# A change to a kernel

A Trainium2 kernel in raw Bass. Each change is traced through the code before it is run; then its result is given, and at the end why.

## The inputs

From the reference program:

~~~python
D_MODEL = 1024
BATCH = 1
SEQ = 1024
DEPTH = 2
CHUNK = 64
N_MIXERS = 3
HEAD_DIM = 64
ROPE_THETA = 10000.0
NORM_EPS = 1e-6
SWA_HEADS = D_MODEL // HEAD_DIM
SWA_KV_HEADS = SWA_HEADS // 8
SWA_GROUP = SWA_HEADS // SWA_KV_HEADS
SWA_WINDOW = 128
SWA_WINDOW_CHUNKS = SWA_WINDOW // CHUNK
SWA_KEYS = SWA_WINDOW_CHUNKS * CHUNK
SWA_Q_WIDTH = SWA_HEADS * HEAD_DIM
SWA_KV_WIDTH = SWA_KV_HEADS * HEAD_DIM
GMLP_BLOCK = 128
GMLP_WIDTH = 2 * D_MODEL
GMLP_GROUPS = 8
GMLP_GROUP_WIDTH = GMLP_WIDTH // GMLP_GROUPS
SB_HEADS = D_MODEL // HEAD_DIM
SB_BLOCK = 128
MLP_HIDDEN = 4 * D_MODEL
N_SWA_LAYERS = (DEPTH + N_MIXERS - 1) // N_MIXERS
N_GMLP_LAYERS = (DEPTH + N_MIXERS - 2) // N_MIXERS
N_SB_LAYERS = (DEPTH + N_MIXERS - 3) // N_MIXERS
MAX_POS_OFFSET = 4096
kernel_name = 'hybrid_chunk_causal_swa_gmlp_stickbreaking_trunk'
~~~

The reference program's inputs, by name, type and shape:

~~~text
x: float32 [1, 1024, 1024]
c: float32 [1, 1024]
positions: int32 [1, 1024]
norm1_gain: float32 [2, 1024]
norm2_gain: float32 [2, 1024]
mod_w: float32 [2, 1024, 6144]
mod_b: float32 [2, 6144]
swa_w_qkv: float32 [1, 1024, 1280]
swa_q_gain: float32 [1, 64]
swa_k_gain: float32 [1, 64]
swa_sinks: float32 [1, 16]
swa_w_o: float32 [1, 1024, 1024]
gmlp_w_uv: float32 [1, 1024, 4096]
gmlp_v_gain: float32 [1, 2048]
gmlp_w_s: float32 [1, 8, 128, 128]
gmlp_s_bias: float32 [1, 8, 128]
gmlp_w_o: float32 [1, 2048, 1024]
sb_w_qkv: float32 [0, 1024, 3072]
sb_w_o: float32 [0, 1024, 1024]
mlp_w1: float32 [2, 1024, 4096]
mlp_w2: float32 [2, 4096, 1024]
~~~

## The kernel

This version passes the check below. Parts that the changes do not touch are left out, as marked.

~~~python
import concourse.bass as bass
from concourse import mybir
from contextlib import ExitStack
D = 1024
S = 1024
P = 128
KC = D // P
HALF = 512
HEADS, KV, HD = 16, 2, 64
GROUP = HEADS // KV
CHUNK = 64
NCH = S // CHUNK
PAD = CHUNK
HIDDEN = 4 * D
MLP_GROUPS = HIDDEN // D
GWIDTH = 2 * D
VCH = GWIDTH // P
EPS = 1e-6
MAGIC = 12582912.0
TWO_PI_1 = 6.28125
TWO_PI_2 = 0.0019350051879882812
TWO_PI_3 = 3.019915981956753e-07
PI = 3.1415925
TWO_PI = 6.283185307179586
LAG = 3
U_Q, U_K, U_V = 0, KC, KC + 1
U_WO = KC + 2
U_MLP = [U_WO + KC, 0]
U_GV = U_MLP[0] + 2 * KC * MLP_GROUPS
U_GU = U_GV + VCH
U_MLP[1] = U_GU + 2 * 2 * KC
UNITS = U_MLP[1] + 2 * KC * MLP_GROUPS
SHIFT1, SCALE1, GATE1, SHIFT2, SCALE2, GATE2 = range(6)
PARTS = 12
def build(nc, x_in, c_in, pos_in, weights, mod_w, cols, mats, ws_in, bias_in, q_dram, v_dram, out):
    f32, f32r, i32 = mybir.dt.float32, mybir.dt.float32r, mybir.dt.int32
    ALU = mybir.AluOpType
    ACT = mybir.ActivationFunctionType
    X = mybir.AxisListType.X
    ctx = ExitStack()
    with ctx:
        def sb(name, shape, dt=f32, where=ctx):
            return where.enter_context(nc.sbuf_tensor(name, shape, dt))
        def sem(name):
            return ctx.enter_context(nc.semaphore(name))
# ... lines 46 to 49 left out
        ident = sb("ident", [P, P])
        ones = sb("ones", [P, P])
        colt = sb("colt", [P, cols.shape[1]])
        mod = sb("mod", [P, PARTS, KC])
        amp = sb("amp", [P, 4, KC])
        cond = sb("cond", [P, 3, KC])
        vmean = sb("vmean", [P, KC, 2])
        vscale = sb("vscale", [P, 2, KC])
        root = sb("root", [P, 4 * KC])
        inv = sb("inv", [P, 4 * KC])
        sink8 = sb("sink8", [P, 2 * 4])
        with ExitStack() as first:
            mod_first = sb("mod_first", [P, 2 * KC, S], where=first)
        h_hi = sb("h_hi", [P, KC, S], f32r)
        h_lo = sb("h_lo", [P, KC, S], f32r)
# ... lines 65 to 67 left out
            v_s = sb("v_s", [P, NCH, P], f32, attn)
# ... lines 69 to 89 left out
            bias = sb("bias", [P, 4, P], f32, gu)
            vf = sb("vf", [P, 2, KC, P], f32, gu)
            u_t = sb("u_t", [P, S], f32, gu)
        mod_acc = sb("mod_acc", [P, S])
        tmp = sb("tmp", [P, 2, S])
        mod_t = sb("mod_t", [P, 2, S])
        sumsq = mod_t[:, 1, :]
        pp = [ctx.enter_context(nc.psum_tensor(f"pp{i}", [P, S], f32)) for i in range(4)]
        ngain = lambda n: colt[:, KC * n:KC * n + KC]
        mod_b = lambda part: colt[:, 4 * KC + KC * part:4 * KC + KC * part + KC]
# ... lines 100 to 111 left out
        c_ld, const_in = sem("c_ld"), sem("const_in")
# ... lines 113 to 119 left out
        mf_used = sem("mf_used")
        mod_mm, mod_done = sem("mod_mm"), sem("mod_done")
        sq_done, ss_done = sem("sq_done"), sem("ss_done")
        ss_mm, sd_done, rs_done = sem("ss_mm"), sem("sd_done"), sem("rs_done")
        rb_done, bc_done = sem("rb_done"), sem("bc_done")
        t_done, nh_done, h_done = sem("t_done"), sem("nh_done"), sem("h_done")
# ... lines 126 to 130 left out
        v_tr, v_cp = sem("v_tr"), sem("v_cp")
# ... lines 132 to 140 left out
        ws_ld, wsz = sem("ws_ld"), sem("wsz")
        sp_mm, t_mul, t_hi = sem("sp_mm"), sem("t_mul"), sem("t_hi")
        late_in = [sem("late_in0"), sem("late_in1")]
        acc_zero = sem("acc_zero")
        sink8_done = sem("sink8_done")
        saved = sem("saved")
        H_N = 2 * KC
        X_WO, X_MLP, X_G = 0, [KC, 7 * KC], 5 * KC
        HID_MLP = [2, 2 + KC * MLP_GROUPS + VCH]
        HID_G = 2 + KC * MLP_GROUPS
        RING_MLP, RING_GV = 2 * KC, 2 * KC + KC * MLP_GROUPS
        def static(*v):
            return all(isinstance(i, int) for i in v)
        block = ctx.enter_context(nc.Block())
        @block.sync
        def _(sp):
            sp.dma_start(cond[:, 0, :], c_in).then_inc(c_ld, 16)
            sp.dma_start(colt[:, :], cols).then_inc(const_in, 16)
            sp.dma_start(ones[:, :], mats[:, 1, :]).then_inc(const_in, 16)
            sp.dma_start(ident[:, :], mats[:, 0, :]).then_inc(const_in, 16)
            sp.dma_start(qa[:, 0, :].bitcast(i32), pos_in).then_inc(pos_s, 16)
            for i in range(4):
                sp.dma_start(x[:, 2 * i:2 * i + 2, :], x_in[:, 2 * i:2 * i + 2, :]).then_inc(x_ld[i], 16)
            for q in range(2 * KC):
                if q == KC:
                    for s in range(2):
                        sp.dma_start(w_raw[:, s, :, :], weights[s]).then_inc(raw_in[s], 16)
                sp.dma_start(mod_first[:, q, :], mod_w[q]).then_inc(mf_in[q], 16)
            def load_block(pair, s):
                sp.wait_ge(lo_done, pair * 2 + (s - 1))
                sp.dma_start(w_raw[:, s, :, :], weights[pair * 2 + s]).then_inc(raw_in[s], 16)
            def save_q(j):
                sp.wait_ge(q_roped, j + 1)
                for i in range(4):
                    head = 4 * (j % 2) + i
                    for part, src in ((0, oa), (1, ob)):
                        sp.dma_start(q_dram[:, j // 2, 32 * part:32 * part + 32, head, :].rearrange("n d t -> d n t"),
                                     src[32 * i:32 * i + 32, j % 2, :].rearrange("d (n t) -> d n t", t=CHUNK)).then_inc(q_out, 16)
# ... lines 179 to 188 left out
            def load_q(t, n, g):
                if not static(t) or t >= 2:
                    sp.wait_ge(sc_mm, t - 1)
                sp.dma_start(qf[:, g, :], q_dram[n, g]).then_inc(qf_in[g], 16)
# ... lines 193 to 207 left out
        def _(pool):
            def split_lo(pair, s):
                pool.wait_ge(hi_done, pair * 2 + (s + 1))
                nc.gpsimd.tensor_tensor(out=w_lo[:, s, :, :], in0=w_raw[:, s, :, :],
                                        in1=w_hi[:, s, :, :].bitcast(f32), op=ALU.subtract).then_inc(lo_done, 1)
# ... lines 213 to 218 left out
            def normalise(t, g):
                pool.wait_ge(p_sum, t + 1)
                nc.gpsimd.tensor_tensor(out=pr[:, g, :, 0:P], in0=pr[:, g, :, 0:P],
                                        in1=small[:, g, 3, :].unsqueeze(2).to_broadcast([P, 4, P]),
                                        op=ALU.mult).then_inc(p_norm, 1)
            with pool.Fori(0, NCH) as n:
                for g in range(KV):
# ... lines 226 to 230 left out
        def _(act):
            def split_hi(pair, s):
                act.wait_ge(raw_in[s], pair * 16 + 16)
                if not static(pair) or pair:
                    act.wait_ge(gemm, pair * 2 + (s - 1))
                nc.scalar.activation(w_hi[:, s, :, :], w_raw[:, s, :, :], ACT.Copy).then_inc(hi_done, 1)
            def load_mod(q, slot):
                if not static(q) or q >= 2:
                    act.wait_ge(mt_used, q - 1)
                late = 0 if static(q) and q < RING_MLP else 2 * KC
                act.dma_start(mod_t[:, slot, :], mod_w[q + (2 * KC + late)]).then_inc(mt_in[slot], 16)
            def square(k, s):
                nc.scalar.activation(tmp[:, s, :], x[:, bass.ds(k, 1), :].rearrange("p a s -> p (a s)"),
                                     ACT.Square).then_inc(sq_done, 1)
            def norm(n):
                act.wait_ge(ss_mm, n + 1)
                nc.scalar.activation(root[:, 0:KC], pp[2][:, 0:KC], ACT.Sqrt, bias=eps, scale=1.0 / D).then_inc(sd_done, 1)
                act.wait_ge(rs_done, n + 1)
                nc.scalar.activation(tmp[:, 1, :].rearrange("p (b m) -> p b m", m=P),
                                     inv[:, 0:KC].unsqueeze(2).to_broadcast([P, KC, P]), ACT.Copy).then_inc(rb_done, 1)
                act.wait_ge(mod_done, 3 * n + 2)
                with act.Fori(0, KC) as k:
                    for half in range(2):
                        cs = slice(HALF * half, HALF * half + HALF)
                        act.wait_ge(t_done, k * 2 + (H_N * n + half + 1))
                        nc.scalar.activation(h_hi[:, bass.ds(k, 1), cs].rearrange("p a s -> p (a s)"), pp[3][:, cs],
                                             ACT.Identity, bias=mod[:, 3 * n, bass.ds(k, 1)]).then_inc(nh_done, 1)
            act.wait_ge(c_ld, 16)
            nc.scalar.activation(cond[:, 1, :], cond[:, 0, :], ACT.Exp, scale=-1.0).then_inc(cexp, 1)
            for k in range(KC):
                if k % 2 == 0:
                    act.wait_ge(x_ld[k // 2], 16)
                if k >= 2:
                    act.wait_ge(ss_done, k - 1)
                square(k, k % 2)
            split_hi(0, 0)
            split_hi(0, 1)
            act.wait_ge(const_in, 48)
            norm(0)
            act.wait_ge(angle, 1)
            nc.scalar.activation(cos[:, :], cos[:, :], ACT.Sin).then_inc(trig, 1)
            nc.scalar.activation(sin[:, :], sin[:, :], ACT.Sin).then_inc(trig, 1)
            def head_roots(j, heads):
                act.wait_ge(q_ss, j + 1)
                nc.scalar.activation(root[:, 0:heads * KC], pp[2][:, 0:heads * KC], ACT.Sqrt,
                                     bias=eps, scale=1.0 / HD).then_inc(q_sd, 1)
                act.wait_ge(q_rc, j + 1)
                spread = tmp[:, 1, :].rearrange("p (b r h d) -> p b r h d", b=KC, h=heads, d=HD // 2)
                for r in range(4 // heads):
                    ins = nc.scalar.activation(spread[:, :, r, :, :],
                                               inv[:, 0:heads * KC].rearrange("p (b h) -> p b h", h=heads)
                                               .unsqueeze(3).to_broadcast([P, KC, heads, HD // 2]), ACT.Copy)
                ins.then_inc(q_rb, 1)
            load_mod(0, 0)
            load_mod(1, 1)
            for j in range(4):
# ... lines 287 to 300 left out
                act.wait_ge(evac[0], j + 1)
                nc.scalar.activation(tmp[:, 0, :], qa[:, slot, :], ACT.Square).then_inc(q_sq, 1)
                act.wait_ge(evac[1], j + 1)
                nc.scalar.activation(tmp[:, 1, :], qb[:, slot, :], ACT.Square).then_inc(q_sq, 1)
                load_mod(4 * j + 3, 1) if j == 0 else load_mod(4 * j + 2, 0)
                head_roots(j, 4)
# ... lines 307 to 309 left out
            act.wait_ge(q_roped, 3)
            nc.scalar.activation(qa[:, 0, :], pp[0][:, :], ACT.Copy).then_inc(evac[0], 1)
            act.wait_ge(q_roped, 4)
            act.wait_ge(evac[0], U_K // 2 + 1)
            nc.scalar.activation(tmp[:, 0, :], qa[:, 0, :], ACT.Square).then_inc(q_sq, 1)
            split_hi(5, 0)
            head_roots(4, KV)
            act.wait_ge(k_normed, 1)
            act.dma_start(qb[0:64, 0, :], qa[64:128, 0, :]).then_inc(k_swap, 16)
            act.dma_start(qb[64:128, 0, :], qa[0:64, 0, :]).then_inc(k_swap, 16)
            act.wait_ge(gemm, U_V + 1)
            nc.scalar.activation(vt[:, PAD:], pp[1][:, :], ACT.Copy).then_inc(evac[1], 1)
            split_hi(5, 1)
            act.wait_ge(k_roped, 2)
            for g in range(KV):
                for part in range(2):
                    act.dma_start(kf[32 * part:32 * part + 32, g, PAD:],
                                  oa[64 * part + 32 * g:64 * part + 32 * g + 32, 0, :]).then_inc(kf_in, 16)
            for j in range(4):
                act.wait_ge(v_tr, j + 1)
                nc.scalar.activation(v_s[:, 4 * j:4 * j + 4, :],
                                     pp[3][:, 0:HALF].rearrange("p (n c) -> p n c", n=4), ACT.Copy).then_inc(v_cp, 1)
            def probs_copy(t, g):
                act.wait_ge(p_tr, t + 1)
                if not static(t) or t >= 2:
                    act.wait_ge(pv_mm, t - 1)
                nc.scalar.activation(pt[:, g, :], pp[1][:, HALF * g:HALF * g + HALF], ACT.Copy).then_inc(p_cp, 1)
            def out_high(t, n, g):
                act.wait_ge(pv_mm, t + 1)
                rows = slice(64 * g, 64 * g + 64)
                nc.scalar.activation(h_hi[rows, :, bass.ds(n * CHUNK, CHUNK)],
                                     pp[2][rows, HALF * g:HALF * g + HALF].rearrange("p (h t) -> p h t", t=CHUNK),
                                     ACT.Copy).then_inc(o_hi, 1)
            def exps(t, g):
                act.wait_ge(p_sub, t + 1)
                nc.scalar.activation(pr[:, g, :, :], pr[:, g, :, :], ACT.Exp, scale=HD ** -0.5).then_inc(p_exp, 1)
            def window(t, n, e):
                if not static(t) or t >= 4:
                    act.wait_ge(pv_mm, t - 2)
                nc.scalar.activation(v_w[:, e, :], v_s[:, bass.ds(n, 1), :].rearrange("p a c -> p (a c)"),
                                     ACT.Copy).then_inc(vw, 1)
            def step(m, b):
                t = m * 4 + b
                if not static(t) or 2 <= t < 2 * NCH + 2:
                    probs_copy(t - 2, b % 2)
                if not static(t) or 3 <= t:
                    out_high(t - 3, m * 2 + ((b + 1) // 2 - 2), (b + 1) % 2)
                if not static(t) or t < 2 * NCH:
                    exps(t, b % 2)
                    if b % 2 == 0:
                        window(t, m * 2 + b // 2, b // 2)
            act.wait_ge(v_cp, 4)
            for b in range(4):
                step(0, b)
# ... lines 364 to 366 left out
            for b in range(7):
                step(NCH // 2 - 1 + b // 4, b % 4)
            def residual(pair0, first=0, count=4, split=True):
                with act.Fori(first, first + count) as i:
                    for s in range(2):
                        if split:
                            act.wait_ge(gemm, (i + pair0) * 2 + (s + 1))
                            split_hi(i + (pair0 + 1), s)
                        act.wait_ge(evac[s], i + (pair0 + 1))
                        square(i * 2 + s, s)
            act.wait_ge(o_lo, 2 * NCH)
            for part in range(2):
                act.dma_start(mod_late[:, KC * part:KC * part + KC, :],
                              mod_w[4 * KC + KC * part:4 * KC + KC * part + KC].rearrange("q p s -> p q s")).then_inc(late_in[part], 16)
            residual(U_WO // 2)
            norm(1)
            def mlp(layer):
                pair0 = U_MLP[layer] // 2
                c0 = KC * MLP_GROUPS * layer
                def group(g, last=False):
                    with act.Fori(0, 4) as i:
                        for s in range(2):
                            c = g * KC + i * 2 + s
                            pair = g * 8 + i + pair0
                            if layer == 0:
                                act.wait_ge(ss_done, g * KC + 2 * KC)
                                load_mod(c + RING_MLP, s)
                            act.wait_ge(gemm, pair * 2 + (s + 1))
                            act.wait_ge(hid, c + (HID_MLP[layer] - 1))
                            nc.scalar.activation(tmp[:, s, :], pp[s][:, :], ACT.Relu).then_inc(relu, 1)
                            split_hi(pair + 1, s)
                            act.wait_ge(evac[s], pair + 1)
                            nc.scalar.activation(hid_hi[:, bass.ds(i * 2 + s, 1), :].rearrange("p a s -> p (a s)"),
                                                 tmp[:, s, :], ACT.Copy).then_inc(hd_hi, 1)
                    if last:
                        residual(g * 8 + (pair0 + 4), 0, 3)
                        residual(g * 8 + (pair0 + 4), 3, 1, split=False)
                    else:
                        residual(g * 8 + (pair0 + 4))
                with act.Fori(0, MLP_GROUPS - layer) as g:
                    group(g)
                if layer:
                    group(MLP_GROUPS - 1, last=True)
            mlp(0)
            norm(2)
            def v_unit(i, s):
                c = i * 2 + s
                load_mod(c + RING_GV, s)
                act.wait_ge(gemm, c + (U_GV + 1))
                split_hi(i + (U_GV // 2 + 1), s)
                if not static(c) or c >= 2:
                    act.wait_ge(vtr_mm, c - 1)
                nc.scalar.activation(tmp[:, s, :], pp[s][:, :], ACT.Gelu).then_inc(evac[s], 1)
            def v_copy(c, s, before):
                act.wait_ge(v_stats, c + 1)
                if not static(before) or before:
                    act.wait_ge(v_saved[s], before * 16)
                nc.scalar.activation(v_out[:, s, :], pp[2][:, :], ACT.Copy).then_inc(v_copied, 1)
                act.wait_ge(v_copied, c + 1)
                act.dma_start(v_dram[c], v_out[:, s, :]).then_inc(v_saved[s], 16)
# ... lines 427 to 444 left out
            with act.Fori(0, 2) as kb:
                act.wait_ge(ss_done, kb * KC + (2 + MLP_GROUPS) * KC)
                groups = bass.ds(kb * 4, 4)
                act.dma_start(ws[0:64, :, :], ws_in[groups, 0:64, :].rearrange("g j i -> j g i")).then_inc(ws_ld, 16)
                act.dma_start(ws[64:128, :, 64:128],
                              ws_in[groups, 64:128, 64:128].rearrange("g j i -> j g i")).then_inc(ws_ld, 16)
                act.dma_start(bias[:, :, :], bias_in[groups].rearrange("g p i -> p g i")).then_inc(ws_ld, 16)
                with act.Fori(0, 4) as i:
                    for s in range(2):
# ... lines 454 to 459 left out
                        act.wait_ge(hid, c + HID_G)
                        nc.scalar.activation(u_t[:, :], pp[s][:, :], ACT.Gelu).then_inc(evac[s], 1)
                        act.wait_ge(t_mul, c + 1)
                        nc.scalar.activation(hid_hi[:, bass.ds(i * 2 + s, 1), :].rearrange("p a s -> p (a s)"),
                                             pp[2][:, :], ACT.Copy).then_inc(t_hi, 1)
                residual(kb * KC + (U_GU // 2 + 4))
            norm(3)
            mlp(1)
        @block.vector
        def _(dve):
            chain = [0]
            def own(ins):
                chain[0] += 1
                ins.then_inc(dv, 1)
                dve.wait_ge(dv, chain[0])
            V = nc.vector
            def add_square(idx, s, first=False):
                dve.wait_ge(sq_done, idx + 1)
                dve.wait_ge(ss_done, idx) if not static(idx) or idx else None
                V.tensor_tensor(out=sumsq, in0=sumsq, in1=tmp[:, s, :], op=ALU.add).then_inc(ss_done, 1)
            def scale_add(tile, k, counter):
                V.scalar_tensor_tensor(out=mod_acc[:, :], in0=tile, scalar=cond[:, 2, bass.ds(k, 1)],
                                       in1=mod_acc[:, :], op0=ALU.mult, op1=ALU.add).then_inc(counter, 1)
            def mod_step(q, k, slot, loads):
                dve.wait_ge(mt_in[slot], loads * 16)
                if not static(q) or q:
                    dve.wait_ge(mt_used, q)
                scale_add(mod_t[:, slot, :], k, mt_used)
            def mod_part(part):
                dve.wait_ge(mod_mm, part + 1)
                V.tensor_tensor(out=mod[:, bass.ds(part, 1), :].rearrange("p a k -> p (a k)"),
                                in0=pp[3][:, HALF:HALF + KC], in1=colt[:, bass.ds(part * KC + 4 * KC, KC)],
                                op=ALU.add).then_inc(mod_done, 1)
                V.memset(mod_acc[:, :], 0.0).then_inc(acc_zero, 1)
                dve.wait_ge(acc_zero, part + 2)
            def deviations(n):
                dve.wait_ge(sd_done, n + 1)
                V.reciprocal(inv[:, 0:KC], root[:, 0:KC]).then_inc(rs_done, 1)
            def norm(n):
                dve.wait_ge(mod_done, 3 * n + 2)
                own(V.scalar_tensor_tensor(out=amp[:, n, :], in0=mod[:, 3 * n + 1, :], scalar=1.0,
                                           in1=colt[:, KC * n:KC * n + KC], op0=ALU.add, op1=ALU.mult))
                dve.wait_ge(bc_done, n + 1)
                def scaled(k, half):
                    cs = slice(HALF * half, HALF * half + HALF)
                    V.scalar_tensor_tensor(out=pp[3][:, cs], in0=x[:, bass.ds(k, 1), cs].rearrange("p a s -> p (a s)"),
                                           scalar=amp[:, n, bass.ds(k, 1)], in1=pp[2][:, cs],
                                           op0=ALU.mult, op1=ALU.mult).then_inc(t_done, 1)
                def low(k, half):
                    cs = slice(HALF * half, HALF * half + HALF)
                    dve.wait_ge(nh_done, k * 2 + (H_N * n + half + 1))
                    V.scalar_tensor_tensor(out=h_lo[:, bass.ds(k, 1), cs].rearrange("p a s -> p (a s)"),
                                           in0=pp[3][:, cs], scalar=mod[:, 3 * n, bass.ds(k, 1)],
                                           in1=h_hi[:, bass.ds(k, 1), cs].rearrange("p a s -> p (a s)").bitcast(f32),
                                           op0=ALU.add, op1=ALU.subtract).then_inc(h_done, 1)
                scaled(0, 0)
                scaled(0, 1)
                with dve.Fori(0, KC - 1) as k:
                    for half in range(2):
                        low(k, half)
                        dve.wait_ge(h_done, k * 2 + (H_N * n + half + 1))
                        scaled(k + 1, half)
                low(KC - 1, 0)
                low(KC - 1, 1)
            V.memset(vscale[:, 0, :], 0.0).then_inc(hid, 1)
            V.memset(vscale[:, 1, :], 0.0).then_inc(hid, 1)
            own(V.memset(sumsq, 0.0))
            V.memset(mod_acc[:, :], 0.0).then_inc(acc_zero, 1)
            dve.wait_ge(cexp, 1)
            own(V.tensor_scalar(cond[:, 1, :], cond[:, 1, :], 1.0, None, ALU.add))
            own(V.reciprocal(cond[:, 1, :], cond[:, 1, :]))
            own(V.tensor_tensor(out=cond[:, 2, :], in0=cond[:, 0, :], in1=cond[:, 1, :], op=ALU.mult))
            dve.wait_ge(const_in, 48)
            V.tensor_scalar(sink8[:, :], colt[:, sink0:sink0 + 2 * 4], 8.0, None, ALU.mult).then_inc(sink8_done, 1)
            for k in range(KC):
                add_square(k, k % 2)
            deviations(0)
            for part in range(2):
                dve.wait_ge(acc_zero, part + 1)
                for k in range(KC):
                    q = part * KC + k
                    dve.wait_ge(mf_in[q], 16)
                    if q:
                        dve.wait_ge(mf_used, q)
                    scale_add(mod_first[:, q, :], k, mf_used)
                mod_part(part)
            norm(0)
            dve.wait_ge(pos_s, 16)
            own(V.tensor_copy(cos[:, :], qa[:, 0, :].bitcast(i32)))
            own(V.tensor_scalar(sin[:, :], cos[:, :], inv_freq, None, ALU.mult))
            own(V.tensor_scalar(cos[:, :], sin[:, :], 1.0 / TWO_PI, MAGIC, ALU.mult, ALU.add))
            own(V.tensor_scalar(cos[:, :], cos[:, :], MAGIC, None, ALU.subtract))
            for part in (TWO_PI_1, TWO_PI_2, TWO_PI_3):
                own(V.scalar_tensor_tensor(out=sin[:, :], in0=cos[:, :], scalar=-part, in1=sin[:, :],
                                           op0=ALU.mult, op1=ALU.add))
            own(V.tensor_scalar(sin[:, :], sin[:, :], -PI, PI, ALU.max, ALU.min))
            own(V.scalar_tensor_tensor(out=cos[:, :], in0=sin[:, :], scalar=-1.0, in1=sin[:, :],
                                       op0=ALU.mult, op1=ALU.max))
            V.tensor_scalar(cos[:, :], cos[:, :], -1.0, PI / 2, ALU.mult, ALU.add).then_inc(angle, 1)
            mod_q = [0]
            def mods(count):
                for _ in range(count):
                    q = mod_q[0]
                    mod_step(q, q % KC, q % 2, q // 2 + 1)
                    mod_q[0] += 1
            def head_reciprocals(j, heads):
                dve.wait_ge(q_sd, j + 1)
                V.reciprocal(inv[:, 0:heads * KC], root[:, 0:heads * KC]).then_inc(q_rc, 1)
                dve.wait_ge(q_bc, j + 1)
            for j in range(4):
# ... lines 570 to 584 left out
                def turn(dst, src, gain, by):
                    own(V.scalar_tensor_tensor(out=dst[:, slot, :], in0=src[:, slot, :], scalar=gain, in1=tmp[:, by, :],
                                               op0=ALU.mult, op1=ALU.mult))
# ... lines 588 to 605 left out
            def sums(t, g):
                dve.wait_ge(p_exp, t + 1)
                if not static(t) or t >= 2:
                    dve.wait_ge(p_norm, t - 1)
                V.tensor_reduce(out=small[:, g, 2, :], in_=pr[:, g, :, :], axis=X, op=ALU.add).then_inc(p_tot, 1)
                dve.wait_ge(p_tot, t + 1)
                V.reciprocal(small[:, g, 3, :], small[:, g, 2, :]).then_inc(p_sum, 1)
# ... lines 613 to 630 left out
            def out_low(t, n, g):
                rows = slice(64 * g, 64 * g + 64)
                cs = bass.ds(n * CHUNK, CHUNK)
                dve.wait_ge(o_hi, t + 1)
                V.tensor_tensor(out=h_lo[rows, :, cs],
                                in0=pp[2][rows, HALF * g:HALF * g + HALF].rearrange("p (h t) -> p h t", t=CHUNK),
                                in1=h_hi[rows, :, cs].bitcast(f32), op=ALU.subtract).then_inc(o_lo, 1)
            def step(m, b):
                t = m * 4 + b
                if not static(t) or 1 <= t < 2 * NCH + 1:
                    sums(t - 1, (b + 1) % 2)
                if not static(t) or t < 2 * NCH:
                    maxima(t, b % 2)
                if not static(t) or 3 <= t:
                    out_low(t - 3, m * 2 + ((b + 1) // 2 - 2), (b + 1) % 2)
# ... lines 646 to 653 left out
            def residual(pair0, n0, gate, first=0, count=4, late=None, zeroed=None):
                with dve.Fori(first, first + count) as i:
                    for s in range(2):
                        xn = x[:, bass.ds(i * 2 + s, 1), :].rearrange("p a s -> p (a s)")
                        dve.wait_ge(gemm, (i + pair0) * 2 + (s + 1))
                        V.scalar_tensor_tensor(out=xn, in0=pp[s][:, :], scalar=mod[:, gate, bass.ds(i * 2 + s, 1)],
                                               in1=xn, op0=ALU.mult, op1=ALU.add).then_inc(evac[s], 1)
                        if zeroed is not None:
                            dve.wait_ge(ss_zero, zeroed)
                        if late is not None:
                            for r in range(2):
                                k = (i - first) * 4 + (2 * s + r)
                                dve.wait_ge(mf_used, k + (2 * KC + KC * late))
                                scale_add(mod_late[:, bass.ds(k + KC * late, 1), :].rearrange("p a s -> p (a s)"), k, mf_used)
                        add_square(i * 2 + (n0 + KC + s), s)
# ... lines 669 to 675 left out
            def mlp(layer):
                pair0 = U_MLP[layer] // 2
                c0 = KC * MLP_GROUPS * layer
                with dve.Fori(0, MLP_GROUPS) as g:
                    with dve.Fori(0, 4) as i:
                        for s in range(2):
                            c = g * KC + i * 2 + s
                            if layer == 0:
                                mod_step(c + RING_MLP, i * 2 + s, s, g * 4 + i + (RING_MLP // 2 + 1))
                            dve.wait_ge(relu, c + (c0 + 1))
                            V.scalar_tensor_tensor(out=tmp[:, s, :], in0=pp[s][:, :], scalar=0.0, in1=tmp[:, s, :],
                                                   op0=ALU.max, op1=ALU.mult).then_inc(evac[s], 1)
                            dve.wait_ge(hd_hi, c + (c0 + 1))
                            V.tensor_tensor(out=hid_lo[:, bass.ds(i * 2 + s, 1), :].rearrange("p a s -> p (a s)"),
                                            in0=tmp[:, s, :],
                                            in1=hid_hi[:, bass.ds(i * 2 + s, 1), :].rearrange("p a s -> p (a s)").bitcast(f32),
                                            op=ALU.subtract).then_inc(hid, 1)
                    if layer == 0:
                        mod_part(g + 6)
                    V.memset(sumsq, 0.0).then_inc(ss_zero, 1)
                    residual(g * 8 + (pair0 + 4), g * KC + X_MLP[layer], 6 * layer + GATE2,
                             zeroed=g + (1 + layer * (MLP_GROUPS + 2)))
# ... lines 698 to 750 left out
        def _(pe):
            T = nc.tensor
            def ready(pair, s):
                pe.wait_ge(lo_done, pair * 2 + (s + 1))
                if not static(pair) or pair:
                    pe.wait_ge(evac[s], pair)
            def products(s, k, hi, lo):
                for w, parts in ((w_hi, (hi, lo)), (w_lo, (hi,))):
                    for r in parts:
                        for half in range(2):
                            cs = slice(HALF * half, HALF * half + HALF)
                            last = T.matmul(pp[s][:, cs], w[:, s, k, :], r[:, k, cs],
                                            start=(k == 0 and w is w_hi and r is hi),
                                            stop=(k == KC - 1 and w is w_lo))
                return last
            def unit(pair, s, hi, lo, chunk_ready=None, hooks=None):
                ready(pair, s)
                for k in range(KC):
                    if chunk_ready:
                        pe.wait_ge(chunk_ready[0], chunk_ready[1] + k)
                    last = products(s, k, hi, lo)
                    if hooks and k in hooks:
                        hooks[k]()
                last.then_inc(gemm, 1)
            def normed_pair(pair, n):
                ready(pair, 0)
                ready(pair, 1)
                for k in range(KC + LAG):
                    if k < KC:
                        pe.wait_ge(h_done, H_N * n + 2 * k + 2)
                        last = products(0, k, h_hi, h_lo)
                        if k == KC - 1:
                            last.then_inc(gemm, 1)
                    if k >= LAG:
                        last = products(1, k - LAG, h_hi, h_lo)
                last.then_inc(gemm, 1)
            def mod_columns(part, counter, count):
                pe.wait_ge(counter, count)
                for k in range(KC):
                    last = T.matmul(pp[3][:, HALF + k:HALF + k + 1], mod_acc[:, P * k:P * k + P], ones[:, 0:1],
                                    start=True, stop=True)
                last.then_inc(mod_mm, 1)
            def token_sums(heads, select, counter):
                src = mod_t[:, 1, :] if select is None else tmp[:, 0, :]
                sel = ones[:, 0:1] if select is None else select
                for b in range(KC):
                    last = T.matmul(pp[2][:, heads * b:heads * b + heads], src[:, P * b:P * b + P], sel,
                                    start=True, stop=True)
                last.then_inc(counter, 1)
            def spread(counter):
                for b in range(KC):
                    last = T.matmul(pp[2][:, P * b:P * b + P], tmp[:, 1, P * b:P * b + P], ident[:, :],
                                    start=True, stop=True)
                last.then_inc(counter, 1)
            def sum_squares(n, squares):
                pe.wait_ge(ss_done, squares)
                token_sums(1, None, ss_mm)
                pe.wait_ge(rb_done, n + 1)
                spread(bc_done)
            pe.wait_ge(const_in, 48)
            sum_squares(0, KC)
            for part in range(2):
                mod_columns(part, mf_used, KC * part + KC)
            def head_squares(j):
                if j == 4:
                    pe.wait_ge(q_sq, 9)
                else:
                    pe.wait_ge(q_sum, j + 1)
                if j:
                    pe.wait_ge(q_cs, 2 * j)
                token_sums(*((KV, sel_k) if j == 4 else (4, sel_q)), q_ss)
            def head_spread(j):
                pe.wait_ge(q_rb, j + 1)
                spread(q_bc)
# ... lines 825 to 842 left out
            def scores(t, n, g):
                pe.wait_ge(qf_in[g], n * 16 + 16)
                if not static(t) or t >= 2:
                    pe.wait_ge(p_sub, t - 1)
                for r in range(4):
                    last = T.matmul(pp[0][:, HALF * g + P * r:HALF * g + P * r + P], qf[:, g, P * r:P * r + P],
                                    kf[:, g, bass.ds(n * CHUNK, P)], start=True, stop=True)
                last.then_inc(sc_mm, 1)
            def turn(t, g):
                pe.wait_ge(p_norm, t + 1)
                if not static(t) or t >= 2:
                    pe.wait_ge(p_cp, t - 1)
                for r in range(4):
                    last = T.transpose(pp[1][:, HALF * g + P * r:HALF * g + P * r + P], pr[:, g, r, 0:P], ident[:, :])
                last.then_inc(p_tr, 1)
            def mix(t, n, g, e):
                pe.wait_ge(p_cp, t + 1)
                pe.wait_ge(vw, n + 1)
                if not static(t) or t >= 2:
                    pe.wait_ge(o_lo, t - 1)
                T.matmul(pp[2][:, HALF * g:HALF * g + HALF], v_w[:, e, :], pt[:, g, :],
                         start=True, stop=True).then_inc(pv_mm, 1)
            def step(m, b):
                t = m * 4 + b
                if not static(t) or t + 1 < 2 * NCH:
                    scores(t + 1, m * 2 + (b + 1) // 2, (b + 1) % 2)
                if not static(t) or 2 <= t < 2 * NCH + 2:
                    mix(t - 2, m * 2 + (b // 2 - 1), b % 2, (b // 2 + 1) % 2)
                if not static(t) or 1 <= t < 2 * NCH + 1:
                    turn(t - 1, (b + 1) % 2)
# ... lines 873 to 891 left out
            def h_units(pair0, first, count=4):
                with pe.Fori(first, count) as i:
                    for s in range(2):
                        unit(i + pair0, s, h_hi, h_lo)
            def hid_units(pair0, hid0, after=None):
                unit(pair0, 0, hid_hi, hid_lo, (hid, hid0 + 1))
                if after:
                    after()
                unit(pair0, 1, hid_hi, hid_lo)
                with pe.Fori(1, 4) as i:
                    for s in range(2):
                        unit(i + pair0, s, hid_hi, hid_lo)
            def mlp(layer):
                pair0 = U_MLP[layer] // 2
                normed_pair(pair0, 2 * layer + 1)
                h_units(pair0, 1)
                def down(g):
                    columns = (lambda: mod_columns(g + 6, mt_used, g * KC + (RING_MLP + KC))) if layer == 0 else None
                    hid_units(g * 8 + (pair0 + 4), g * KC + HID_MLP[layer], columns)
                down(0)
                with pe.Fori(1, MLP_GROUPS) as g:
                    h_units(g * 8 + pair0, 0)
                    down(g)
            mlp(0)
            sum_squares(2, (2 + MLP_GROUPS) * KC)
            def v_turn(c, s, pair):
                pe.wait_ge(evac[s], pair + 1)
                if not static(c) or c:
                    pe.wait_ge(v_copied, c)
                for b in range(KC):
                    last = T.transpose(pp[2][:, P * b:P * b + P], tmp[:, s, P * b:P * b + P], ident[:, :])
                last.then_inc(vtr_mm, 1)
# ... lines 924 to 943 left out
            def blend(c, s, kb, i):
                pe.wait_ge(vn, c + 1)
                pe.wait_ge(ws_ld, kb * 48 + 48)
                pe.wait_ge(hid, c + HID_G)
                for b in range(KC):
                    last = T.matmul(pp[2][:, P * b:P * b + P], vf[:, s, b, :],
                                    ws[:, bass.ds(i, 1), :].rearrange("p a t -> p (a t)"), start=True, stop=True)
                last.then_inc(sp_mm, 1)
# ... lines 952 to 959 left out
def kernel(x, c, positions, norm1_gain, norm2_gain, mod_w, mod_b, swa_w_qkv, swa_q_gain, swa_k_gain,
# ... lines 961 to 965 left out
    def blocks(w):
        k, n = w.shape
        return w.reshape(k // D, KC, P, n // P, P).transpose(0, 3, 2, 1, 4)
    def columns(v):
        return v.reshape(-1, P).T
# ... lines 971 to 979 left out
    def mlp_blocks(layer):
        up, down = blocks(f["w1"][layer])[0], blocks(f["w2"][layer])
        for g in range(MLP_GROUPS):
            order.extend((up[KC * g:KC * g + KC], down[g]))
# ... lines 984 to 989 left out
    half = np.concatenate([f["qg"][0][:HD // 2]] * 4), np.concatenate([f["qg"][0][HD // 2:]] * 4)
# ... lines 991 to 993 left out
    cols = np.concatenate(
        [columns(g) for g in (f["n1"][0], f["n2"][0], f["n1"][1], f["n2"][1])]
        + [columns(f["mb"].reshape(-1))]
        + [a[:, None] for a in (half[0], half[1], kgain, np.tile(freq, 4), np.full(P, EPS, np.float32))]
# ... lines 998 to 1013 left out
    dram = {k: nc.dram_tensor(k, a.shape, mybir.dt.from_np(a.dtype), kind="ExternalInput").ap() for k, a in arrays.items()}
    q_dram = nc.dram_tensor("q_dram", (NCH, KV, HD, GROUP, CHUNK), mybir.dt.float32, kind="Internal").ap()
    v_dram = nc.dram_tensor("v_dram", (VCH, P, S), mybir.dt.float32, kind="Internal").ap()
    out = nc.dram_tensor("out", (KC, P, S), mybir.dt.float32, kind="ExternalOutput").ap()
# ... lines 1018 to 1021 left out
~~~

## The check

Each version is built for the chip and then run in the instruction-level simulator with its race detector on. The run must end, and the outputs must be finite and agree with the reference within bounds. A version can fail by a data race, a semaphore race, a deadlock, NaN or inf, wrong values, a read of memory that it has not written, or a refusal by the build. The simulator fills memory that was never written with NaN and refuses most reads of bytes that still belong to an earlier tile. The race detector takes semaphore waits and drains, with what follows from them, as order. Queue order serves between TensorE's matmuls and transposes, except in the row-tile case below; on another engine it does not order a compute instruction's write after an earlier compute instruction's read, whatever the distance. It also counts as data races, when nothing orders them, two engines on one PSUM bank and 32-partition quadrant, reads included; two matmuls from different row tiles of one tiling mode into one bank and quadrant; and two Pool instructions in which different Q7 cores both read or both write the same 16 partitions, the cores being counted from each operand's start partition. A wait on an engine's compute instruction covers its earlier compute instructions. Most reads of SBUF or PSUM bytes last written under another tensor's name are refused, padding included.

## Change 1, to the kernel above

~~~diff
--- before.py
+++ after.py
@@ -144,7 +144,6 @@
         acc_zero = sem("acc_zero")
         sink8_done = sem("sink8_done")
         saved = sem("saved")
-        H_N = 2 * KC
         X_WO, X_MLP, X_G = 0, [KC, 7 * KC], 5 * KC
         HID_MLP = [2, 2 + KC * MLP_GROUPS + VCH]
         HID_G = 2 + KC * MLP_GROUPS
@@ -242,19 +241,16 @@
             def square(k, s):
                 nc.scalar.activation(tmp[:, s, :], x[:, bass.ds(k, 1), :].rearrange("p a s -> p (a s)"),
                                      ACT.Square).then_inc(sq_done, 1)
-            def norm(n):
+            def deviations(n):
                 act.wait_ge(ss_mm, n + 1)
                 nc.scalar.activation(root[:, 0:KC], pp[2][:, 0:KC], ACT.Sqrt, bias=eps, scale=1.0 / D).then_inc(sd_done, 1)
-                act.wait_ge(rs_done, n + 1)
-                nc.scalar.activation(tmp[:, 1, :].rearrange("p (b m) -> p b m", m=P),
-                                     inv[:, 0:KC].unsqueeze(2).to_broadcast([P, KC, P]), ACT.Copy).then_inc(rb_done, 1)
+            def norm(n):
                 act.wait_ge(mod_done, 3 * n + 2)
-                with act.Fori(0, KC) as k:
-                    for half in range(2):
-                        cs = slice(HALF * half, HALF * half + HALF)
-                        act.wait_ge(t_done, k * 2 + (H_N * n + half + 1))
-                        nc.scalar.activation(h_hi[:, bass.ds(k, 1), cs].rearrange("p a s -> p (a s)"), pp[3][:, cs],
-                                             ACT.Identity, bias=mod[:, 3 * n, bass.ds(k, 1)]).then_inc(nh_done, 1)
+                with act.Fori(0, KC // 2) as i:
+                    for s in range(2):
+                        act.wait_ge(t_done, i * 2 + (KC * n + s + 1))
+                        nc.scalar.activation(h_hi[:, bass.ds(i * 2 + s, 1), :].rearrange("p a s -> p (a s)"), tmp[:, s, :],
+                                             ACT.Identity, bias=mod[:, 3 * n, bass.ds(i * 2 + s, 1)]).then_inc(nh_done, 1)
             act.wait_ge(c_ld, 16)
             nc.scalar.activation(cond[:, 1, :], cond[:, 0, :], ACT.Exp, scale=-1.0).then_inc(cexp, 1)
             for k in range(KC):
@@ -263,9 +259,10 @@
                 if k >= 2:
                     act.wait_ge(ss_done, k - 1)
                 square(k, k % 2)
+            act.wait_ge(const_in, 48)
+            deviations(0)
             split_hi(0, 0)
             split_hi(0, 1)
-            act.wait_ge(const_in, 48)
             norm(0)
             act.wait_ge(angle, 1)
             nc.scalar.activation(cos[:, :], cos[:, :], ACT.Sin).then_inc(trig, 1)
@@ -320,15 +317,15 @@
             act.wait_ge(gemm, U_V + 1)
             nc.scalar.activation(vt[:, PAD:], pp[1][:, :], ACT.Copy).then_inc(evac[1], 1)
             split_hi(5, 1)
+            for j in range(4):
+                act.wait_ge(v_tr, j + 1)
+                nc.scalar.activation(v_s[:, 4 * j:4 * j + 4, :],
+                                     pp[3][:, 0:HALF].rearrange("p (n c) -> p n c", n=4), ACT.Copy).then_inc(v_cp, 1)
             act.wait_ge(k_roped, 2)
             for g in range(KV):
                 for part in range(2):
                     act.dma_start(kf[32 * part:32 * part + 32, g, PAD:],
                                   oa[64 * part + 32 * g:64 * part + 32 * g + 32, 0, :]).then_inc(kf_in, 16)
-            for j in range(4):
-                act.wait_ge(v_tr, j + 1)
-                nc.scalar.activation(v_s[:, 4 * j:4 * j + 4, :],
-                                     pp[3][:, 0:HALF].rearrange("p (n c) -> p n c", n=4), ACT.Copy).then_inc(v_cp, 1)
             def probs_copy(t, g):
                 act.wait_ge(p_tr, t + 1)
                 if not static(t) or t >= 2:
@@ -379,6 +376,7 @@
                 act.dma_start(mod_late[:, KC * part:KC * part + KC, :],
                               mod_w[4 * KC + KC * part:4 * KC + KC * part + KC].rearrange("q p s -> p q s")).then_inc(late_in[part], 16)
             residual(U_WO // 2)
+            deviations(1)
             norm(1)
             def mlp(layer):
                 pair0 = U_MLP[layer] // 2
@@ -408,6 +406,7 @@
                 if layer:
                     group(MLP_GROUPS - 1, last=True)
             mlp(0)
+            deviations(2)
             norm(2)
             def v_unit(i, s):
                 c = i * 2 + s
@@ -463,6 +462,7 @@
                         nc.scalar.activation(hid_hi[:, bass.ds(i * 2 + s, 1), :].rearrange("p a s -> p (a s)"),
                                              pp[2][:, :], ACT.Copy).then_inc(t_hi, 1)
                 residual(kb * KC + (U_GU // 2 + 4))
+            deviations(3)
             norm(3)
             mlp(1)
         @block.vector
@@ -491,40 +491,41 @@
                                 in0=pp[3][:, HALF:HALF + KC], in1=colt[:, bass.ds(part * KC + 4 * KC, KC)],
                                 op=ALU.add).then_inc(mod_done, 1)
                 V.memset(mod_acc[:, :], 0.0).then_inc(acc_zero, 1)
-                dve.wait_ge(acc_zero, part + 2)
+                dve.wait_ge(acc_zero, part)
             def deviations(n):
                 dve.wait_ge(sd_done, n + 1)
-                V.reciprocal(inv[:, 0:KC], root[:, 0:KC]).then_inc(rs_done, 1)
+                own(V.reciprocal(inv[:, 0:KC], root[:, 0:KC]))
+                V.tensor_tensor(out=tmp[:, 1, :].rearrange("p (b m) -> p b m", m=P),
+                                in0=ident[:, :].unsqueeze(1).to_broadcast([P, KC, P]),
+                                in1=inv[:, 0:KC].unsqueeze(2).to_broadcast([P, KC, P]), op=ALU.mult).then_inc(rb_done, 1)
             def norm(n):
                 dve.wait_ge(mod_done, 3 * n + 2)
                 own(V.scalar_tensor_tensor(out=amp[:, n, :], in0=mod[:, 3 * n + 1, :], scalar=1.0,
                                            in1=colt[:, KC * n:KC * n + KC], op0=ALU.add, op1=ALU.mult))
                 dve.wait_ge(bc_done, n + 1)
-                def scaled(k, half):
-                    cs = slice(HALF * half, HALF * half + HALF)
-                    V.scalar_tensor_tensor(out=pp[3][:, cs], in0=x[:, bass.ds(k, 1), cs].rearrange("p a s -> p (a s)"),
-                                           scalar=amp[:, n, bass.ds(k, 1)], in1=pp[2][:, cs],
+                def scaled(k, s):
+                    if not static(k) or k >= 2:
+                        dve.wait_ge(h_done, k + (KC * n - 1))
+                    V.scalar_tensor_tensor(out=tmp[:, s, :], in0=x[:, bass.ds(k, 1), :].rearrange("p a s -> p (a s)"),
+                                           scalar=amp[:, n, bass.ds(k, 1)], in1=pp[2][:, :],
                                            op0=ALU.mult, op1=ALU.mult).then_inc(t_done, 1)
-                def low(k, half):
-                    cs = slice(HALF * half, HALF * half + HALF)
-                    dve.wait_ge(nh_done, k * 2 + (H_N * n + half + 1))
-                    V.scalar_tensor_tensor(out=h_lo[:, bass.ds(k, 1), cs].rearrange("p a s -> p (a s)"),
-                                           in0=pp[3][:, cs], scalar=mod[:, 3 * n, bass.ds(k, 1)],
-                                           in1=h_hi[:, bass.ds(k, 1), cs].rearrange("p a s -> p (a s)").bitcast(f32),
+                def low(k, s):
+                    dve.wait_ge(nh_done, k + (KC * n + 1))
+                    V.scalar_tensor_tensor(out=h_lo[:, bass.ds(k, 1), :].rearrange("p a s -> p (a s)"),
+                                           in0=tmp[:, s, :], scalar=mod[:, 3 * n, bass.ds(k, 1)],
+                                           in1=h_hi[:, bass.ds(k, 1), :].rearrange("p a s -> p (a s)").bitcast(f32),
                                            op0=ALU.add, op1=ALU.subtract).then_inc(h_done, 1)
                 scaled(0, 0)
-                scaled(0, 1)
-                with dve.Fori(0, KC - 1) as k:
-                    for half in range(2):
-                        low(k, half)
-                        dve.wait_ge(h_done, k * 2 + (H_N * n + half + 1))
-                        scaled(k + 1, half)
-                low(KC - 1, 0)
+                scaled(1, 1)
+                with dve.Fori(0, KC // 2 - 1) as i:
+                    for s in range(2):
+                        low(i * 2 + s, s)
+                        scaled(i * 2 + (s + 2), s)
+                low(KC - 2, 0)
                 low(KC - 1, 1)
             V.memset(vscale[:, 0, :], 0.0).then_inc(hid, 1)
             V.memset(vscale[:, 1, :], 0.0).then_inc(hid, 1)
             own(V.memset(sumsq, 0.0))
-            V.memset(mod_acc[:, :], 0.0).then_inc(acc_zero, 1)
             dve.wait_ge(cexp, 1)
             own(V.tensor_scalar(cond[:, 1, :], cond[:, 1, :], 1.0, None, ALU.add))
             own(V.reciprocal(cond[:, 1, :], cond[:, 1, :]))
@@ -533,17 +534,27 @@
             V.tensor_scalar(sink8[:, :], colt[:, sink0:sink0 + 2 * 4], 8.0, None, ALU.mult).then_inc(sink8_done, 1)
             for k in range(KC):
                 add_square(k, k % 2)
-            deviations(0)
             for part in range(2):
-                dve.wait_ge(acc_zero, part + 1)
+                acc = mod_acc[:, :] if part == 0 else tmp[:, 0, :]
                 for k in range(KC):
                     q = part * KC + k
                     dve.wait_ge(mf_in[q], 16)
                     if q:
                         dve.wait_ge(mf_used, q)
-                    scale_add(mod_first[:, q, :], k, mf_used)
-                mod_part(part)
+                    if k == 0:
+                        V.tensor_scalar(acc, mod_first[:, q, :], cond[:, 2, 0:1], None, ALU.mult).then_inc(mf_used, 1)
+                    else:
+                        V.scalar_tensor_tensor(out=acc, in0=mod_first[:, q, :], scalar=cond[:, 2, k:k + 1],
+                                               in1=acc, op0=ALU.mult, op1=ALU.add).then_inc(mf_used, 1)
+                if part == 0:
+                    deviations(0)
+            for part in range(2):
+                dve.wait_ge(mod_mm, part + 1)
+                V.tensor_tensor(out=mod[:, part, :], in0=pp[3][:, HALF + KC * part:HALF + KC * part + KC],
+                                in1=mod_b(part), op=ALU.add).then_inc(mod_done, 1)
             norm(0)
+            V.memset(mod_acc[:, :], 0.0).then_inc(acc_zero, 1)
+            dve.wait_ge(acc_zero, 1)
             dve.wait_ge(pos_s, 16)
             own(V.tensor_copy(cos[:, :], qa[:, 0, :].bitcast(i32)))
             own(V.tensor_scalar(sin[:, :], cos[:, :], inv_freq, None, ALU.mult))
@@ -777,17 +788,18 @@
                 ready(pair, 1)
                 for k in range(KC + LAG):
                     if k < KC:
-                        pe.wait_ge(h_done, H_N * n + 2 * k + 2)
+                        pe.wait_ge(h_done, KC * n + k + 1)
                         last = products(0, k, h_hi, h_lo)
                         if k == KC - 1:
                             last.then_inc(gemm, 1)
                     if k >= LAG:
                         last = products(1, k - LAG, h_hi, h_lo)
                 last.then_inc(gemm, 1)
-            def mod_columns(part, counter, count):
+            def mod_columns(part, counter, count, acc=None, place=0):
                 pe.wait_ge(counter, count)
+                acc = mod_acc[:, :] if acc is None else acc
                 for k in range(KC):
-                    last = T.matmul(pp[3][:, HALF + k:HALF + k + 1], mod_acc[:, P * k:P * k + P], ones[:, 0:1],
+                    last = T.matmul(pp[3][:, HALF + place + k:HALF + place + k + 1], acc[:, P * k:P * k + P], ones[:, 0:1],
                                     start=True, stop=True)
                 last.then_inc(mod_mm, 1)
             def token_sums(heads, select, counter):
@@ -802,15 +814,22 @@
                     last = T.matmul(pp[2][:, P * b:P * b + P], tmp[:, 1, P * b:P * b + P], ident[:, :],
                                     start=True, stop=True)
                 last.then_inc(counter, 1)
+            def spread_norm(n):
+                pe.wait_ge(rb_done, n + 1)
+                for half in range(2):
+                    cs = slice(HALF * half, HALF * half + HALF)
+                    last = T.matmul(pp[2][:, cs], ones[:, :], tmp[:, 1, cs], start=True, stop=True)
+                last.then_inc(bc_done, 1)
             def sum_squares(n, squares):
                 pe.wait_ge(ss_done, squares)
                 token_sums(1, None, ss_mm)
-                pe.wait_ge(rb_done, n + 1)
-                spread(bc_done)
+                spread_norm(n)
             pe.wait_ge(const_in, 48)
-            sum_squares(0, KC)
-            for part in range(2):
-                mod_columns(part, mf_used, KC * part + KC)
+            pe.wait_ge(ss_done, KC)
+            token_sums(1, None, ss_mm)
+            mod_columns(0, mf_used, KC)
+            spread_norm(0)
+            mod_columns(1, mf_used, 2 * KC, tmp[:, 0, :], KC)
             def head_squares(j):
                 if j == 4:
                     pe.wait_ge(q_sq, 9)
~~~

### Trace

**Step 1. Hunks in order.**
- Constants: `H_N` is removed.
- ACT `norm` is split. `deviations(n)` keeps the square root. The Copy into `tmp[:, 1, :]` and its `rs_done` wait go. The loop now reads `tmp[:, s, :]` in full rows instead of halves of `pp[3]`.
- ACT start: `const_in` and `deviations(0)` move ahead of `split_hi(0, *)`.
- ACT: the `v_s` copies move ahead of the `k_roped` wait and the `kf` DMAs.
- ACT: `deviations(1)`, `(2)` and `(3)` are added before their norms.
- DVE `mod_part`: the wait becomes `acc_zero >= part`.
- DVE `deviations`: it now builds the diagonal in `tmp[:, 1, :]` and raises `rb_done`.
- DVE `norm`: `scaled` and `low` use `tmp` slots.
- DVE start: the first `mod_acc` memset goes. Part 0 accumulates in `mod_acc`, part 1 in `tmp[:, 0, :]`. Both reads of `pp[3]` come after both accumulations, and a memset follows `norm(0)`.
- PE: the `h_done` count changes, `mod_columns` gains `acc` and `place`, `spread_norm` is new, and the opening order changes.

**Step 2. `norm` counts.** `t_done` rises 8 per norm. ACT at i=0 waits for 8n+1 and 8n+2, at i=1 for 8n+3 and 8n+4, at i=3 for 8n+7 and 8n+8. DVE issues `scaled(0,0)`, `scaled(1,1)`, then `low(0,0)`, which waits `nh_done >= 8n+1`. Next `scaled(2,0)` waits `h_done >= 2 + 8n - 1 = 8n+1`, which is `low(0)` complete. At i=2, s=1, `low(5)` is followed by `scaled(7,1)`, waiting for 8n+6, again that `low`. The tail is `low(6)` and `low(7)`. PE waits `KC * n + k + 1`, and k=7 gives 8n+8. Does overwriting slot 0 meet ACT's read? `low` waited `nh_done` for that read. The counts hold, with no cycle.

**Step 3. `mod_first` against `h_hi` and `h_lo`.** `mod_first` takes 16 × 4096 = 65536 bytes per partition, and the two h tensors overlay it. ACT's first `h_hi` write waits `mod_done >= 2`, which follows `mod_mm >= 2`, which follows `mf_used >= 16`. DVE itself waits `mod_mm >= 2` before `low` writes `h_lo`. Every read of `mod_first` is therefore finished.

**Step 4. The `tmp` slots at the start.** DVE `deviations(0)` writes `tmp[:, 1, :]`, last read by `add_square(7, 1)`. It waits `sd_done >= 1`, behind ACT's `ss_mm >= 1`, behind PE's `ss_done >= 8`. That orders the write. Part 1 writes `tmp[:, 0, :]` later still. PE reads slot 1 in `spread_norm` behind `rb_done`, and `scaled(1, 1)` overwrites it behind `bc_done`. PE reads slot 0 in `mod_columns(1, ...)`, and `scaled(0, 0)` overwrites it after DVE's `mod_mm >= 2`. Both are ordered.

**Step 5. `deviations` operands and value.** `own` covers the reciprocal before the multiply reads `inv`. `ident` is loaded, since DVE passed `const_in >= 48`. All inputs are fp32 in SBUF. `ones.T @ diag` puts each token's inverse root in every partition, as `pp[2]` needs. The two matmuls are 512 columns each, one bank. `pp[2][:, 0:8]`, read by the square root, is overwritten only behind `rb_done`, which follows `sd_done`. For n = 1 to 3 the DVE calls are in left-out lines.

**Step 6. `acc_zero` and `mod_acc`.** The memset after `norm(0)` gives 1, and DVE waits for 1. Part 2's memset gives 2 and waits for 2. Part 6 gives 6 if every part passes through `mod_part`. The memset follows `mod_mm >= 1`, so PE has finished reading `mod_acc` for part 0. At k=0 the `tensor_scalar` writes before any accumulate reads, so no unwritten byte is read. Each following k waits `mf_used >= q`.

**Step 7. `pp[3]` at the start.** Part 0 is written by `mod_columns(0, mf_used, KC)` to columns 512 to 519. Part 1 is written by `mod_columns(1, mf_used, 2 * KC, tmp[:, 0, :], KC)` to columns 520 to 527. `pp[3]` is `[P, 1024]` fp32, 4096 bytes, two banks. Both ranges lie in its second bank, bytes 2080 to 2111 for part 1 and 2048 to 2079 for part 0. The stationary operand has 128 columns, so all four quadrants are written.

DVE then runs `dve.wait_ge(mod_mm, part + 1)` with part=0 and reads `pp[3][:, HALF + KC * part:...]`. Does anything keep PE out of that bank meanwhile? PE enters part 1 on `pe.wait_ge(counter, count)`, that is `mf_used >= 16`. DVE raises `mf_used` to 16 with its last accumulate, before the read of part 0 is issued. PE's preceding gate, `rb_done >= 1`, was raised earlier still. So PE has no wait on `mod_done` or anything later than the read.

In the other direction, `mod_mm >= 1` covers only the first eight columns' matmuls. The second `mod_mm` increment is awaited after the part 0 read. With `mod_mm` at 1 long since and `mf_used` at 16, both sides become ready at once. The DVE read of columns 512 to 519 and the PE writes of 520 to 527 are unordered on one bank and all quadrants.

**Step 8. Was this ordered before?** Formerly `mod_part(0)` read `pp[3]` before part 1's accumulations raised `mf_used` to 16, so PE's second call followed the read. Moving both reads behind both accumulations removed that chain. Disjoint columns do not help: the Trainium skill's PSUM page says two engines on the same bank and quadrant collide even at different addresses, and asks for guarding by bank and quadrant.

**Step 9. Remaining places.** The opening has no cycle: ACT needs `ss_mm`, PE needs `ss_done` of 8, DVE supplies it and then `mf_used` 8, and PE reaches `spread_norm` after `sd_done` let DVE raise `rb_done`. `load_mod(1, 1)` overwrites `sumsq` after ACT passed `ss_mm >= 1`. The `v_s` move depends on PE's `v_tr` code, which is left out, so whether PE waits for `kf_in` first cannot be read. `normed_pair` completes `gemm` only after `h_done` reaches 8n+8, so ACT's later `tmp` writes follow the last `low`.

**Step 10. Weighing.** The one fault found is the missing order between DVE's read of part 0 and PE's part 1 matmuls in the second bank of `pp[3]`. It lies in straight-line code near the start, needs no left-out line, and no schedule supplies the missing wait. Values would probably be right, as the columns differ. The forecast is a data race, of the PSUM bank kind, reported before any later stage.

Verdict before the run: it fails with a data race (chance of passing: 5 in 100).

### Result

The version failed with a data race.

~~~text
PsumBankConflict: PSUM bank conflict (core 0): PE WRITE(pp3) and the earlier DVE READ(pp3) both use PSUM bank 7, partitions 0-31, and nothing orders them: the earlier instruction is DVE instruction #34 and engine PE is only synchronized with DVE instructions through #33.
Prior Instruction I-1655 : DVE TensorTensor wait:S[mod_mm]>=1 out=[dt.float32@mod_set:[[96, 128], [1, 8]]] in=[dt.float32@pp3_set+512:[[1024, 128], [1, 8]], dt.float32@colt_set+32:[[163, 128], [1, 8]]] op=AluOpType.add  update:S[mod_done]++1
Current Instruction I-3541 :  PE Matmult wait:S[mf_used]>=16 out=[dt.float32@pp3_set+520:[[1024, 128], [1, 1]]] in=[dt.float32@ones_set:[[128, 128], [1, 1]], dt.float32@tmp_set:[[2048, 128], [1, 128]]] start_tensor_calc=True stop_tensor_calc=True tile_size=(128, 128) tile_position=(0, 0) 
~~~

## Trying a fix

Step 7 already found this. DVE instruction #34 is its part 0 read at column 512 after `mod_mm >= 1`; I-3541 is PE's part 1 write at column 520 after `mf_used >= 16`. PE knows DVE only through #33, and both use bank 7. DVE's part 0 read must wait for both PE groups.

~~~diff
--- before.py
+++ after.py
@@ -550,5 +550,5 @@
                     deviations(0)
             for part in range(2):
-                dve.wait_ge(mod_mm, part + 1)
+                dve.wait_ge(mod_mm, 2)
                 V.tensor_tensor(out=mod[:, part, :], in0=pp[3][:, HALF + KC * part:HALF + KC * part + KC],
                                 in1=mod_b(part), op=ALU.add).then_inc(mod_done, 1)
~~~

With `mod_mm >= 2`, both groups of PE writes precede either DVE read in bank 7. No cycle arises: PE's second group needs only `mf_used` 16 and `rb_done` 1, which DVE raises earlier. The counts of `norm` and `acc_zero` hold on recount. The main risk is the moved `v_s` copies: left-out PE lines may wait for `kf_in` first, or `v_s` may overlay bytes still in use. A pass is likelier than not. Chance of passing: 80 in 100.

The patched version passed the check.

The run confirms that the `mod_mm >= 2` wait orders both reads after both matmul groups; the patched version was not run on a chip. The patch cures the fault: DVE's part 0 read can no longer overlap PE's part 1 matmuls. "must wait" is too strong: PE could wait for `mod_done >= 1` instead. "needs only" is false: PE also needs `const_in` 48 and `ss_done` 8. The `v_s` risk rested on left-out lines.

## Why change 1 failed

The deciding rule comes from the check's text and the Trainium skill's PSUM page: two engines may not use one bank and quadrant unordered, even at disjoint columns.

Before the change, DVE issued the read in `mod_part(0)` ahead of part 1's accumulations. A wait on an engine's compute instruction covers its earlier compute instructions, so the last accumulation's count implied a finished read.

A chip could be harmed too, if the accesses overlap in time (not run): the skill measures PSUM_COLLISION, status 1004 and wrong read data.

The trace in hindsight. The forecast was right. Steps 7 and 8 decided it and hold. The patched version changes one wait and keeps the new `norm` counts and `spread_norm`, which supports steps 2 and 5, though no run tested those hunks alone. Its pass also answers step 9's open doubt about the moved `v_s` copies under this check; that doubt rested on left-out `v_tr` code. Step 5's norms 1 to 3 and step 6's "if every part passes through `mod_part`" rested on left-out lines too. Step 10's "Values would probably be right, as the columns differ" does not carry over to a chip, where a colliding read mostly returns wrong data even at disjoint columns of the bank.

To carry over. When a PSUM read is moved behind work whose semaphore releases the next PE write, check that the writer's wait still covers the read, or, where the columns differ, make the read wait for that write. Compare by bank and quadrant, since packing results into neighbouring columns of one bank does not separate the engines.
